# A change to a kernel

A Trainium2 kernel in raw Bass. Each change is traced through the code before it is run; then its result is given, and at the end why.

## The inputs

From the reference program:

~~~python
D_MODEL = 1024
BATCH = 1
SEQ = 512
DEPTH = 2
GRID_W = 64
CTX_LEN = 256
Q_BLOCK = 128
EPS = 1e-6
ROPE_BASE = 10000.0
H_A = 8
Q_LORA = 384
KV_LORA = 256
NOPE_A = 64
ROPE_A = 32
V_A = 64
H_B = 4
DH_B = 64
V_B = 2 * DH_B
D_FF = 2816
CONV_W = 3
QKV_B = H_B * 2 * DH_B
IN_W = Q_LORA + KV_LORA + ROPE_A + 3 * QKV_B + 2 * D_MODEL
A_HEADS = 8
HEAD_DIM = 64
A_WIDTH = A_HEADS * HEAD_DIM
IDX_HEADS = 4
IDX_DIM = 64
TOPK_MAX = 256
ATTN_SCALE = HEAD_DIM ** -0.5
IDX_SCALE = (IDX_DIM ** -0.5) * (IDX_HEADS ** -0.5)
ROPE_THETA = 500000.0
ROT_DIM = HEAD_DIM // 4
B_HEADS = 4
B_DK = 32
B_DV = 64
B_KWIDTH = B_HEADS * B_DK
B_VWIDTH = B_HEADS * B_DV
GATE_RANK = 16
GATE_TAU = 16.0
CHUNK = 64
POOL_WINDOWS = (2, 4, 8, 16)
C_GROUPS = 4
C_GROUP_DIM = 64
C_WIDTH = C_GROUPS * C_GROUP_DIM
MIX_WIDTH = A_WIDTH + B_VWIDTH + C_WIDTH
IN_WIDTH = sum(SPLIT_SIZES)
CONV_WIDTH = 3
_drawn_inputs = setup_inputs
def setup_inputs(seed=0):
    out = dict(first_inputs(seed))
    for name, value in second_inputs(seed + 1).items():
        if name != "x":
            out[name + "_2"] = value
    return out
def setup_inputs(seed=0):
    import zlib
    import numpy as np
    out = dict(_drawn_inputs(seed))
    spreads = {}
    factors = {'g_mix': 5.568,
     'g_ffn': 3.047,
     'g_q': 8.0,
     'g_kv': 8.0,
     'lam_q1': 4.593,
     'lam_k1': 4.801,
     'lam_q2': 4.577,
     'lam_k2': 5.167,
     'g_sub': 4.843,
     'conv_b': 4.653,
     'b_gate_2': 8.0,
     'gla_norm_g_2': 5.886,
     'norm2_g_2': 2.749,
     'conv_b_2': 6.677,
     'final_norm_g_2': 2.842}
    for name, (base, spread) in spreads.items():
        noise = np.random.default_rng([zlib.crc32(name.encode()), seed]).standard_normal(out[name].shape)
        drawn = base * np.exp(spread * noise) if base else spread * noise
        out[name] = __import__('jax').numpy.asarray(drawn.astype(out[name].dtype))
    for name, factor in factors.items():
        out[name] = (out[name] * factor).astype(out[name].dtype)
    return out
~~~

## The kernel

This version passes the check below. Parts that the changes do not touch are left out, as marked.

~~~python
import math
import numpy as np
import concourse.bass as bass
import concourse.mybir as mybir
from concourse.alu_op_type import AluOpType as ALU
P = 128
D = 1024
DC = D // P
CTX, SEQ = 256, 512
TOK = CTX + SEQ
LAYERS = 2
EPS = 1e-6
H_A, NOPE, ROPE_A, V_A = 8, 64, 32, 64
QK_A = NOPE + ROPE_A
Q_LORA, KV_LORA = 384, 256
H_B, DH_B = 4, 64
F = 2816
FC = F // P
GRID_W = 64
ROPE_BASE = 10000.0
MODS = 6 * DC
# ... lines 22 to 29 left out
PAD = max(POOL_WINDOWS)
HALVES = (256, 128, 64, 32, 16)
QT = SEQ // P
NORM_BANK = 7
TILE_COLS = P
SLAB_TILES = 8
SLAB = SLAB_TILES * TILE_COLS
RAW_SLOTS, SPLIT_SLOTS = 2, 2
ACC_BANKS = 4
NEG = -1e30
TAKEN = -3e38
BANK = 512
# ... lines 42 to 61 left out
COLS, NCOLS = param_columns()
LORA_SLABS, UP_A_SLABS = 6, H_A * QK_A // P // 2 + 1 + 1
MIX_SLABS = LORA_SLABS + H_B + UP_A_SLABS + H_B + 4 + 3 * DC
OUT_SLABS = DC
FFN_SLABS = 2 * FC + 3 * DC
HALF = FC // 2
BOTH_DOWN = HALF * DC // SLAB_TILES
BOTH_SLABS = 2 * (2 * HALF + BOTH_DOWN)
APART = CTX + 2
WIDE = APART + SEQ
# ... lines 72 to 75 left out
ADA_GROUPS = ([(0, m) for m in range(2 * DC)], [(0, m) for m in range(2 * DC, MODS)],
              [(1, m) for m in range(2 * DC, MODS)], [(1, m) for m in range(2 * DC)])
ADA_VECTORS = (2, 2, 1, 2)
ADA_SLOTS = (16, 2, 2, 4)
ADA_AFTER = {**{n: 2 for n in range(2, 8)}, 8: 1, 9: 1, **{n: 2 for n in range(10, 15)}, 21: 5, 22: 3}
DOWN_AT = [MIX_SLABS + OUT_SLABS + 2 * HALF + half * (2 * HALF + BOTH_DOWN) for half in range(2)]
# ... lines 82 to 84 left out
    return sum(len(range(slot, len(tiles), slots)) for tiles, slots in zip(ADA_GROUPS[:group], ADA_SLOTS) if slot < slots)
# ... lines 86 to 88 left out
    def add(self, k=1):
        self.n += k
        return self
    def now(self, back=0, times=1):
        v = (self.n - back) * times
        return v if self.i is None else self.i * (self.per * times) + v
# ... lines 95 to 99 left out
class Loop:
    def __init__(self, eng, turns, *counts):
        self.fori, self.turns, self.counts = eng.Fori(0, turns), turns, counts
    def __enter__(self):
        i = self.fori.__enter__()
        for c, per in self.counts:
            c.enter(i, per)
        return i
    def __exit__(self, *e):
        self.fori.__exit__(*e)
        for c, _ in self.counts:
            c.leave(self.turns)
def groups_of(l):
    return [(0, CTX), (CTX, SEQ)] if l == 0 else [(CTX, SEQ)]
BOTH = [(0, CTX), (CTX, SEQ)]
LAT = [(CTX, SEQ)]
def roped(tiles):
    events, pending = [], None
    for name, groups, rope in tiles:
# ... lines 119 to 128 left out
    G = groups_of(l)
    events = [e for m in range(3) for e in tile_of(("cq", m), G)]
    events += [e for m in range(2) for e in tile_of(("ckv", m), BOTH)] + tile_of(("kr", 0), BOTH)
    events += [("norm", "squares", None)] + tile_of(("dq", 0), G) + [("rot", ("kr", 0), None)] + tile_of(("dq", 1), G)
    events += [("norm", "sums", None), ("rot", ("dq", 0), None)] + tile_of(("dq", 2), G)
    events += [("norm", "spread", None), ("rot", ("dq", 1), None)] + tile_of(("dq", 3), G) + [("rot", ("dq", 2), None)]
# ... lines 135 to 138 left out
    G = groups_of(l)
    after = {("qr", 0): ("dq", 3), ("qr", 1): ("qr", 0), ("qn", 0): ("qr", 1)}
# ... lines 141 to 150 left out
    steps = steps_of(l)
# ... lines 152 to 193 left out
MIX_ORDER = (6, 7, 0, 1, 2, 3, 4, 5)
IN2_AT = [LAYERS * (MIX_SLABS + OUT_SLABS) + BOTH_SLABS + FFN_SLABS + l * (IN2_SLABS + OUT_SLABS + FFN_SLABS)
          for l in range(LAYERS)]
POOL_SLABS = [range(n + 5, n + 20) for n in IN2_AT]
# ... lines 198 to 203 stand in the diff
    ctx = ExitStack()
    with ctx:
# ... lines 206 to 219 left out
        mod = sb("mod", [P, LAYERS, MODS, 2])
        gain = sb("gain", [P, 2, DC, 2])
# ... lines 222 to 230 left out
        KB = 1024
        def ph(name, kb, shape, dt=F32):
            return sb(name, shape, dt, at=PH + int(kb * KB))
        FW = 48 + -(-2 * HALF * WIDE * 4 // 32) * 32 / KB
# ... lines 235 to 241 left out
        h_hl = ph("h_hl", 0, [P, 2, DC, TOK], F32R)
        M = 48
        SEQS = (TOK, SEQ)
# ... lines 245 to 267 left out
        def chunks(name, l, places):
# ... lines 269 to 274 left out
        unB = [[ph(f"unB{l}{i}", a + w * i, [P, SEQS[l]]) for i in range(2)] for l, a, w in ((0, 60, 3), (1, 131, 2))]
        gate_b = [[ph(f"gate_b{l}{i}", a + w * i, [P, SEQS[l]]) for i in range(2)] for l, a, w in ((0, 138, 3), (1, 135, 2))]
# ... lines 277 to 283 stand in the diff
        h2 = ph("h2", 0, [P, 2, DC, SEQ], F32R)
        g_hl = ph("g_hl", 32, [P, 2, FC, SEQ], F32R)
        FT = 32 + 2 * FC * 2
# ... lines 287 to 291 left out
        h2w = ph("h2w", 0, [P, 2, DC, TOK], F32R)
        gw_hl = ph("gw_hl", 48, [P, 2, HALF, WIDE], F32R)
# ... lines 294 to 300 stand in the diff
        qi = ph("qi", 56, [P, 2, SEQ])
# ... lines 302 to 310 left out
        sumR = [ph(f"sumR{i}", FT + 14.5 + 2 * i, [P, SEQ]) for i in range(2)]
# ... lines 312 to 340 left out
        ps = ctx.enter_context(nc.psum_tensor("ps", [P, 8, BANK], F32))
        def col(name, j=0, w=1, rows=slice(0, P)):
            a, _ = COLS[name]
            return par[rows, a + j:a + j + w]
        def banks(b, n):
            return ps[:, b:b + 2, :].rearrange("p b n -> p (b n)")[:, 0:n]
        def sem(name):
            return ctx.enter_context(nc.semaphore(name))
# ... lines 349 to 352 left out
        slab_used = sem("slab_used")
        acc_ready = sem("acc_ready")
# ... lines 355 to 361 left out
        acc_taken = sem("acc_taken")
        sq_ready = sem("sq_ready")
        sq_summed = sem("sq_summed")
# ... lines 365 to 374 left out
        x_loaded = sem("x_loaded")
        x_ready = sem("x_ready")
# ... lines 377 to 402 left out
        pool_ready = sem("pool_ready")
# ... lines 404 to 409 stand in the diff
        gl_scaled = sem("gl_scaled")
# ... lines 411 to 416 left out
        def _(sp):
# ... lines 418 to 472 left out
        def _(pe):
            slab, res, sq, hl = Count(), Count(), Count(), Count()
            items, outs, norms, added = Count(), Count(), Count(), Count()
            def open_slab():
                slab.add()
                pe.wait_ge(split_done, slab.now())
                return split[:, (slab.n - 1) % SPLIT_SLOTS]
            owner = {}
            def open_acc(n, bank=None):
                res.add()
                if bank is not None:
                    if bank in owner:
                        pe.wait_ge(acc_taken, owner[bank])
                    owner[bank] = res.n
                    return ps[:, bank, 0:n]
                if res.n > ACC_BANKS or res.i is not None:
                    pe.wait_ge(acc_taken, res.now(back=ACC_BANKS))
                return ps[:, (res.n - 1) % ACC_BANKS, 0:n]
            def product(o, w, t, a, first, last):
                wh, wl = (w[:, j, t * P:(t + 1) * P] for j in range(2))
# ... lines 493 to 506 stand in the diff
                nc.tensor.matmul(o, col(perm, 0, P), src, start=True, stop=True).then_inc(acc_ready, 1)
            def norm(segs, sums, heads=1):
                tiles = norm_sums(segs, sums, heads)
                norm_spread(0, tiles, heads)
# ... lines 511 to 530 left out
            def norm_spread(first, count, heads=1, signal=rstd_spread):
                pe.wait_ge(rstd_ready, norms.now())
                for t in range(count):
                    j = first + t
                    for h in range(heads):
                        n = P // heads
                        mm = nc.tensor.matmul(ps[h * n:(h + 1) * n, ACC_BANKS + t // QT, (t % QT) * P:(t % QT + 1) * P],
                                              rstd[:, j * heads + h:j * heads + h + 1].to_broadcast([P, n]),
                                              col("ident", 0, P), start=True, stop=True)
                mm.then_inc(signal, 1)
            def wait_hl(n):
                hl.add(n)
                pe.wait_ge(hl_ready, hl.now())
# ... lines 544 to 547 left out
            def lambdas():
                pe.wait_ge(loaded, 32)
                pe.wait_ge(v_lam, LAYERS)
# ... lines 551 to 568 stand in the diff
                    names = [events[0][1], next(n for _, n, _ in events if n != events[0][1])]
                    first = [[g for kind, n, g in events if kind == "gemm" and n == name] for name in names]
# ... lines 571 to 574 left out
                for kind, name, g in events:
                    if kind == "gemm":
                        t0, K, opens, closes, last = weight(name)
# ... lines 578 to 593 left out
                    elif kind == "gate":
# ... lines 595 to 597 left out
                        nc.tensor.matmul(o, col(f"w_gate{layer}", 0, P, r), wi_rows[r, :], start=True, stop=True,
                                         tile_position=(GATE_ROW, 0)).then_inc(acc_ready, 1)
                    else:
                        rotate(perm(name), src(name), at["kgw" if name == "ki" else name])
            def ropes_of(l):
                tiles = {"kr": lambda m: kr[l][:, CTX:TOK], "qr": lambda m: qr[l][:, m, SEQS[l] - SEQ:],
                         "dq": lambda m: dq[l][:, m, SEQS[l] - SEQ:], "dk": lambda m: dk[l][:, m, CTX:TOK]}
# ... lines 605 to 611 stand in the diff
                    if what == "sums":
                        placed["tiles"] = norm_sums([(3, own_tokens(l, G)), (2, BOTH)], sumL[l])
                    elif what == "spread":
                        norm_spread(0, placed["tiles"])
                def act(name):
                    if name[0] in ("qr", "qn"):
                        return from_first(cq_hl[l], l)
                    return cols(ckv_hl[l] if name[0] == "kn" else h_hl)
# ... lines 620 to 653 left out
            def from_first(t, l):
                def of(k, g):
                    c = g[0] - (TOK - SEQS[l])
                    return t[:, 0, k, c:c + g[1]], t[:, 1, k, c:c + g[1]]
                return of
# ... lines 659 to 794 left out
            def mixed(l):
# ... lines 796 to 799 left out
                def gate():
                    w = open_slab()
                    for g in G:
                        gemm(w, 0, DC, cols(h_hl), g, g == G[-1])
# ... lines 804 to 823 left out
                for _ in range(2, DC):
                    gate()
# ... lines 826 to 845 stand in the diff
                    w, o = open_slab(), open_acc(SEQ)
                    for k in range(DC):
                        if n == 0 and k == 0:
                            wait_hl(DC - 1)
# ... lines 850 to 858 stand in the diff
                    mm.then_inc(slab_used, 1)
            def ffn(n, raised=False):
                if raised:
# ... lines 862 to 890 stand in the diff
# ... lines 891 to 893 left out
# ... lines 894 to 903 stand in the diff
                            for o, g in zip(os, BOTH):
                                mm = product(o, w, t % SLAB_TILES, wide(k, g), k == 0, k == HALF - 1)
# ... lines 906 to 912 stand in the diff
                    gemm(w, 0, DC, cols(h2w), g, g == BOTH[-1])
            def in2(l):
                src = {"qa": qa, "ka": ka, "qi": qi}
# ... lines 916 to 919 left out
                first = res.n
# ... lines 921 to 1033 left out
            def mixed2(l):
# ... lines 1035 to 1041 stand in the diff
                if l == 0:
# ... lines 1043 to 1050 left out
            for l in range(LAYERS):
                in2(l)
                gla(l)
# ... lines 1054 to 1067 stand in the diff
                res.add()
                if closes:
                    slab.add()
                    act.wait_ge(slab_used, slab.now())
                else:
                    acc.add()
                    act.wait_ge(acc_ready, acc.now())
                return ps[:, (res.n - 1) % ACC_BANKS if bank is None else bank, 0:n]
            def bring(dst, src, func=copy, closes=False, **kw):
                nc.scalar.activation(dst, src, func, **kw).then_inc(acc_taken, 1)
                if closes:
                    split_high()
            def split_high():
                n = cut.n
                cut.add()
                if n >= N_SLABS:
                    return
                act.wait_ge(raw_ready[n % RAW_SLOTS], n // RAW_SLOTS * 16 + 16)
                if n >= SPLIT_SLOTS:
                    act.wait_ge(slab_used, n - SPLIT_SLOTS + 1)
                nc.scalar.activation(split[:, n % SPLIT_SLOTS, 0, :], raw[:, n % RAW_SLOTS, :], copy).then_inc(hi_split, 1)
            def pass_slab():
                slab.add()
                act.wait_ge(slab_used, slab.now())
                split_high()
            def step(ins):
# ... lines 1094 to 1105 stand in the diff
                        dst = ring[squared.n % 2]
                        if squared.n > 2:
                            act.wait_ge(sq_summed, squared.now(back=2))
                    nc.scalar.activation(dst[:, c], src(k), ACT.Square).then_inc(sq_ready, 1)
            def roots(n, first=0):
                norms.add()
# ... lines 1112 to 1117 stand in the diff
                xm = x[:, m, CTX:TOK]
                if gains is not None:
                    nc.scalar.activation(h2[:, 0, m, :], xm, ACT.Identity, scale=gains(m)).then_inc(hi_ready, 1)
                for i, scale in enumerate(scales):
                    dst = sumR[i]
                    if m:
                        squared.add()
                        dst = sqR[squared.n % 2]
# ... lines 1126 to 1155 left out
            def settle(l, kind, name, g, bank=None):
# ... lines 1157 to 1164 left out
                else:
# ... lines 1166 to 1177 left out
                    else:
                        bring(d, o, closes=closes)
# ... lines 1180 to 1190 stand in the diff
                        silu_c(1)
# ... lines 1192 to 1271 left out
            def mixed(l):
# ... lines 1273 to 1280 left out
                def gate(m):
                    if m >= 2:
                        act.wait_ge(merge_done, merges.now() + m - 1)
                    nc.scalar.activation(ga[l][:, m, :], ga[l][:, m, :], ACT.Sigmoid).then_inc(gate_ready, 1)
                    for g in G:
                        bring(gate_b[l][m % 2][:, own(g)], take(g[1], g == G[-1]), ACT.Sigmoid, closes=g == G[-1])
# ... lines 1287 to 1310 left out
                for k in range(DC - 2, DC):
# ... lines 1312 to 1334 stand in the diff
                    j = m % 2
                    full.add()
                    convs.add()
                    act.wait_ge(full_ready, full.now(back=2))
# ... lines 1339 to 1363 left out
            def down(gains, scales, turns):
                if turns:
                    act.dma_start(pos[:, :], pos_in).then_inc(rope_in, 16)
                for m in range(DC):
# ... lines 1368 to 1370 left out
                    if turns and m in (4, 5):
                        angs.add()
                        act.wait_ge(ang_ready, angs.now())
                        table = (sin_t, cos_t)[m - 4]
# ... lines 1375 to 1383 stand in the diff
                    convs.add()
                    act.wait_ge(full_ready, full.now(back=2))
# ... lines 1386 to 1390 left out
                    nc.scalar.activation(saw[:, :], caw[:, :], ACT.Silu).then_inc(silu_done, 1)
# ... lines 1392 to 1398 stand in the diff
                    for m in range(DC):
# ... lines 1400 to 1407 stand in the diff
                dsts = {"qa": qa, "ka": ka, "qi": qi, "rb": rb}
# ... lines 1409 to 1411 left out
                def gemm(name):
# ... lines 1413 to 1558 left out
        def _(dve):
# ... lines 1560 to 1621 left out
            def wait_spread():
                spreads.add()
                dve.wait_ge(rstd_spread, spreads.now())
# ... lines 1625 to 1636 left out
            def norm(segs, sums, ring, un):
                inverse([seg[0:3] for seg in segs], sums, ring)
                scale_rows(segs, un)
            def scale_rows(segs, un):
                at, j, last = 0, 0, None
                for K, groups, _, src, gains, shift, dst in segs:
                    c = span(groups)
                    for k in range(K):
# ... lines 1645 to 1647 left out
                        for g in groups:
                            cg = slice(g[0], g[0] + g[1])
                            ins = nc.vector.scalar_tensor_tensor(u[:, cg], src(k, cg), gains(k, g),
                                                                 spread(ACC_BANKS, at + (g[0] - c.start) // P, g[1]),
                                                                 ALU.mult, ALU.mult)
                        ins.then_inc(full_ready, 1)
# ... lines 1654 to 1657 left out
                        last = (u[:, c], dst(k, c), shifts)
# ... lines 1659 to 1664 stand in the diff
                    nc.vector.scalar_tensor_tensor(h2[:, 1, m, :], x[:, m, CTX:TOK], gains(m), h2[:, 0, m, :].bitcast(F32),
# ... lines 1666 to 1696 left out
            def pair(t):
                return lambda k, c: (t[:, 0, k, c], t[:, 1, k, c])
            def lat_col(g):
                return slice(0, 1) if g[0] == CTX else slice(1, 2)
# ... lines 1701 to 1717 left out
            def add_bias(group):
                dve.wait_ge(ada_used, ada.now())
                (l, m), n = ADA_GROUPS[group][0], len(ADA_GROUPS[group])
                tiles = mod[:, l, m:m + n, :]
                nc.vector.tensor_tensor(tiles, tiles, col(f"b_ada{l}", m, n).unsqueeze(2).to_broadcast([P, n, 2]), ALU.add)\
                    .then_inc(mod_ready, 1)
                dve.wait_ge(mod_ready, group + 1)
# ... lines 1725 to 1743 left out
            def gains_of(l, j):
                m = DC * (1 + 3 * j)
                name = ("g_mix", "g_ffn")[j]
                v(nc.vector.scalar_tensor_tensor(gain[:, j, :, :], mod[:, l, m:m + DC, :], 1.0,
                                                 col(f"{name}{l}", 0, 2 * DC).rearrange("p (k v) -> p k v", v=2),
                                                 ALU.add, ALU.mult))
# ... lines 1750 to 1760 left out
            def turn(l, name):
# ... lines 1762 to 1770 left out
                else:
                    dst, tab = dk[l][:, m, CTX:TOK], ropeB[l]
                dve.wait_ge(acc_taken, res.now())
                rope(dst, rot[l][k % 2][:, :], tab[:, 0, :], tab[:, 1, :]).then_inc(rot_done, 1)
            def settle(l, kind, name, g):
# ... lines 1776 to 1778 left out
# ... lines 1779 to 1789 stand in the diff
                brief = [seg[0:3] for seg in segs]
# ... lines 1791 to 1864 left out
            def mixed(l):
# ... lines 1866 to 1873 left out
                def gate():
                    split_low()
                    res.add(len(G))
# ... lines 1877 to 1914 left out
# ... lines 1915 to 1932 stand in the diff
                v(nc.vector.tensor_scalar(dst[:, 0:n], u[:, 0:n], wc(0), at(b), ALU.mult, ALU.add))
# ... lines 1934 to 1942 stand in the diff
                w, b = COLS[f"conv_w{l}"][0], COLS[f"conv_b{l}"][0]
                for m in range(FC):
# ... lines 1945 to 1947 left out
                    dve.wait_ge(acc_taken, res.now())
                    conv(ca, ua[j], n, w, b, 2 * FC, m).then_inc(conv_done, 1)
                    split_low()
                    res.add()
# ... lines 1952 to 1958 stand in the diff
# ... lines 1959 to 1961 left out
            def take_scaled(dst, slab, factors):
                res.add()
# ... lines 1964 to 1977 stand in the diff
# ... lines 1978 to 1980 left out
                for m in range(FC):
# ... lines 1982 to 1985 left out
                    if m == 0:
                        copied.add()
                        dve.wait_ge(rs_ready, copied.now())
                    take_scaled(ua[j][:, 2:SEQ + 2], FFN2_AT[l] + 2 * m, rs_up[:, :])
                    conv(ca, ua[j], SEQ, w, b, FC, m).then_inc(conv_done, 1)
                    split_low()
                    take_scaled(ub[j][:, 0:SEQ], FFN2_AT[l] + 2 * m + 1, rs_up[:, :])
# ... lines 1993 to 2011 stand in the diff
                    res.add(2)
                    dve.wait_ge(acc_taken, res.now())
                    conv(caw, uaw[j], WIDE, w, b, 2 * FC, m).then_inc(conv_done, 1)
# ... lines 2015 to 2022 left out
                for half in range(2):
# ... lines 2024 to 2028 left out
                    group = 2 + half
                    free_place()
                    dve.wait_ge(c_ready, group + 1)
                    some = len(ADA_GROUPS[group]) // DC
                    for m in range(DC):
                        ada_tiles(group, m * some, some)
# ... lines 2035 to 2045 stand in the diff
# ... lines 2046 to 2224 left out
            def mixed2(l):
# ... lines 2226 to 2234 left out
                    nc.vector.tensor_tensor(mix[:, 4 + k, :], unG[k][:, :], rb[:, k, :], ALU.mult).then_inc(full_ready, 1)
# ... lines 2236 to 2242 stand in the diff
                if l == 0:
# ... lines 2244 to 2264 left out
            def split_low(n):
                pool.wait_ge(hi_split, n + 1)
                nc.gpsimd.tensor_tensor(split[:, n % SPLIT_SLOTS, 1, :], raw[:, n % RAW_SLOTS, :],
                                        split[:, n % SPLIT_SLOTS, 0, :].bitcast(F32), ALU.subtract).then_inc(split_done, 1)
# ... lines 2269 to 2401 left out
    def span(c0, n=P):
# ... lines 2403 to 2416 left out
        for half in range(2):
# ... lines 2418 to 2429 left out
        c0 = Q_LORA + KV_LORA + ROPE_A
# ... lines 2431 to 2433 left out
        parts = {"qn": np.ascontiguousarray(uq[:, :, 0:NOPE]).reshape(Q_LORA, -1),
                 "qr": np.ascontiguousarray(uq[:, :, NOPE:]).reshape(Q_LORA, -1)}
# ... lines 2436 to 2440 left out
        slab([t for j in range(H_A // 2) for t in rows(kn, span(j * P))])
# ... lines 2442 to 2448 left out
        def gate(m):
            slab(rows(w, span(c0 + D + m * P)))
# ... lines 2451 to 2467 left out
        parts = np.zeros((D, P), np.float32)
# ... lines 2469 to 2472 left out
        for c0 in (2644, 2772, 1860, 1988, 2372, 2500):
# ... lines 2474 to 2512 left out
~~~

## The check

Each version is built for the chip and then run in the instruction-level simulator with its race detector on. The run must end, and the outputs must be finite and agree with the reference within bounds. A version can fail by a data race, a semaphore race, a deadlock, NaN or inf, wrong values, a read of memory that it has not written, or a refusal by the build. The simulator fills memory that was never written with NaN and refuses most reads of bytes that still belong to an earlier tile.

## Change 1, to the kernel above

~~~diff
--- before.py
+++ after.py
@@ -198,6 +198,7 @@
 OUT2_AT = [n + IN2_SLABS for n in IN2_AT]
 FFN2_AT = [n + OUT_SLABS for n in OUT2_AT]
 DOWN1_AT = IN2_AT[0] - 3 * DC
+OUT1_AT = [MIX_SLABS, 2 * MIX_SLABS + OUT_SLABS + BOTH_SLABS]
 DOWN2_AT = [n + 2 * FC for n in FFN2_AT]
 def build(nc, wstream, ada_w, c_in, params, x_in, rope_tab, pos_in, cnt_in, out):
     from contextlib import ExitStack
@@ -277,7 +278,6 @@
         y_a, y_b = ([[ph(f"{n}{l}{i}", at[l][i], [P, SEQS[l]]) for i in range(2)] for l in range(LAYERS)]
                     for n, at in (("y_a", ((144, 51), (139, 141))), ("y_b", ((48, 54), (143, 145)))))
         m_hl = [ph(f"m_hl{l}", 0, [P, 2, DC, SEQS[l]], F32R) for l in range(LAYERS)]
-        evo = [ph(f"evo{i}", 119 + 2 * i, [P, SEQ]) for i in range(4)]
         sumN = [ph(f"sumN{i}", M + 15 * i, [P, TOK]) for i in range(2)]
         sqN = [ph(f"sqN{i}", M + 3 + 3 * i, [P, TOK]) for i in range(2)]
         unN = [ph(f"unN{i}", M + 9 + 3 * i, [P, TOK]) for i in range(2)]
@@ -294,7 +294,7 @@
         uaw, ubw = ([ph(f"{n}{i}", FW + (2 * i + j) * 3.0625, [P, WIDE + 2]) for i in range(2)]
                     for j, n in enumerate(("uaw", "ubw")))
         caw, cbw, saw = (ph(n, FW + 12.25 + 3.03125 * j, [P, WIDE]) for j, n in enumerate(("caw", "cbw", "saw")))
-        evw = [ph(f"evw{i}", FW + 12.25 + 2 * i, [P, SEQ]) for i in range(4)]
+        sumD, sqD = ph("sumD", FW + 12.25, [P, TOK]), [ph(f"sqD{i}", FW + 15.28125 + 3.03125 * i, [P, TOK]) for i in range(2)]
         qa = ph("qa", 32, [P, 4, SEQ])
         ka = ph("ka", 40, [P, 4, SEQ])
         va = ph("va", 48, [P, QT, 512])
@@ -404,6 +404,7 @@
         g_step = sem("g_step")
         stored = sem("stored")
         final_ready = sem("final_ready")
+        part_ready = sem("part_ready")
         raised_spread = sem("raised_spread")
         rs_ready = sem("rs_ready")
         tab_made = sem("tab_made")
@@ -493,14 +494,14 @@
                 nc.tensor.matmul(o, wh, a[0], start=first, stop=False)
                 nc.tensor.matmul(o, wh, a[1], start=False, stop=False)
                 return nc.tensor.matmul(o, wl, a[0], start=False, stop=last)
-            def gemm(w, t0, K, act, g, closes, bank=None):
+            def gemm(w, t0, K, act, g, closes, bank=None, signal=acc_ready):
                 o = open_acc(g[1], bank)
                 for k in range(K):
                     mm = product(o, w, t0 + k, act(k, g), k == 0, k == K - 1)
                 if closes:
                     mm.then_inc(slab_used, 1)
                 else:
-                    mm.then_inc(acc_ready, 1)
+                    mm.then_inc(signal, 1)
             def rotate(perm, src, after, bank=None):
                 pe.wait_ge(acc_taken, after)
                 o = open_acc(SEQ, bank)
@@ -551,18 +552,36 @@
                 o = open_acc(2 * LAYERS)
                 nc.tensor.matmul(o, col("ones", 0, P), lam_p[:, :, :].rearrange("p l j -> p (l j)"), start=True, stop=True)\
                     .then_inc(acc_ready, 1)
-            def first_two(groups, act, order=range(DC), before_last=None):
+            def first_two(groups, act):
                 ws = [open_slab() for _ in groups]
                 accs = [[open_acc(g[1]) for g in gs] for gs in groups]
-                for n, k in enumerate(order):
-                    if n == 6 and before_last is not None:
-                        before_last()
+                for k in range(DC):
                     wait_hl(1)
                     for w, os, gs in zip(ws, accs, groups):
                         for o, g in zip(os, gs):
-                            mm = product(o, w, k, act(k, g), n == 0, n == DC - 1)
+                            mm = product(o, w, k, act(k, g), k == 0, k == DC - 1)
+                            if k == DC - 1:
+                                mm.then_inc(slab_used if g == gs[-1] else acc_ready, 1)
+            def two_products(groups, act, order=range(DC), between=None):
+                ws, accs, early = [], [], DC - 2
+                for s in range(2):
+                    ws.append(open_slab())
+                    accs.append([open_acc(g[1]) for g in groups])
+                    for n in range(early):
+                        if s == 0:
+                            wait_hl(1)
+                        for o, g in zip(accs[s], groups):
+                            product(o, ws[s], order[n], act(order[n], g), n == 0, False)
+                if between is not None:
+                    between()
+                for s in range(2):
+                    for n in range(early, DC):
+                        if s == 0:
+                            wait_hl(1)
+                        for o, g in zip(accs[s], groups):
+                            mm = product(o, ws[s], order[n], act(order[n], g), False, n == DC - 1)
                             if n == DC - 1:
-                                mm.then_inc(slab_used if g == gs[-1] else acc_ready, 1)
+                                mm.then_inc(slab_used if g == groups[-1] else part_ready, 1)
             def project(events, weight, act, perm, src, fresh=False, norm_step=None, layer=None, at=None):
                 at, w = dict(at or {}), None
                 if fresh:
@@ -605,7 +624,10 @@
                 return (lambda name: "perm_a" if name[0] in ("kr", "qr") else "perm_b"), lambda name: tiles[name[0]](name[1])
             placed = {}
             def mla(l):
-                norm([(DC, BOTH)], sumN)
+                if l == 0:
+                    norm([(DC, BOTH)], sumN)
+                else:
+                    chunk_norm(BOTH, sumD)
                 G = groups_of(l)
                 perm, src = ropes_of(l)
                 def step(what):
@@ -826,20 +848,25 @@
                     w = open_slab()
                     branch_a(w)
                     branch_b(w)
-                first_two([G, G], from_first(m_hl[l], l))
+                two_products(G, from_first(m_hl[l], l))
                 for _ in range(2, DC):
                     w = open_slab()
                     for g in G:
-                        gemm(w, 0, DC, from_first(m_hl[l], l), g, g == G[-1])
-            def raised_sums(i, adds):
+                        gemm(w, 0, DC, from_first(m_hl[l], l), g, g == G[-1], signal=part_ready)
+            def chunk_sums(sums, tiles, adds, first=0):
                 norms.add()
                 added.add(adds)
                 pe.wait_ge(var_ready, norms.now(back=1))
                 pe.wait_ge(sq_summed, added.now())
-                for t in range(QT):
-                    mm = nc.tensor.matmul(ps[:, NORM_BANK, i * QT + t:i * QT + t + 1], sumR[i][:, t * P:(t + 1) * P],
-                                          col("ones"), start=t == 0, stop=t == QT - 1)
+                for n, t in enumerate(tiles):
+                    mm = nc.tensor.matmul(ps[:, NORM_BANK, first + n:first + n + 1], sums[:, t * P:(t + 1) * P],
+                                          col("ones"), start=n == 0, stop=n == len(tiles) - 1)
                 mm.then_inc(sums_ready, 1)
+            def chunk_norm(groups, sums, first=0):
+                tiles = [(c0 - first) // P + t for c0, n in groups for t in range(n // P)]
+                sq.add(DC * len(groups))
+                chunk_sums(sums, tiles, (DC - 1) * len(groups))
+                norm_spread(0, len(tiles))
             def raised_products(two):
                 sq.add(2 * DC if two else DC)
                 for n in range(3):
@@ -850,9 +877,9 @@
                         elif n == 0 and k == DC - 1:
                             wait_hl(1)
                         elif n == 1 and k == 1:
-                            raised_sums(0, 2 * DC - 3 if two else DC - 1)
+                            chunk_sums(sumR[0], range(QT), 2 * DC - 3 if two else DC - 1)
                         elif n == 1 and k == 4 and two:
-                            raised_sums(1, 1)
+                            chunk_sums(sumR[1], range(QT), 1, QT)
                         elif n == 2 and k == 0:
                             norm_spread(0, 2 * QT if two else QT, signal=raised_spread)
                         mm = product(o, w, k, own(h2)(k, (0, SEQ)), k == 0, k == DC - 1)
@@ -862,29 +889,34 @@
                     raised_products(False)
                     gemm(open_slab(), 0, DC, own(h2), (0, n), True)
                 else:
-                    norm([(DC, [(0, n)])], sumN)
+                    chunk_norm(LAT, sumN[0], CTX)
                     first_two([[(0, n)]] * 2, own(h2))
                     for _ in range(2):
                         gemm(open_slab(), 0, DC, own(h2), (0, n), True)
                 with Loop(pe, FC // 2 - 1, (slab, 4), (res, 4)):
                     for _ in range(4):
                         gemm(open_slab(), 0, DC, own(h2), (0, n), True)
-                wait_hl(FC)
                 act = own(g_hl)
-                with Loop(pe, 2, (slab, 12), (res, 4)):
-                    for _ in range(4):
-                        o = open_acc(n)
-                        for k in range(FC):
-                            if k % SLAB_TILES == 0:
-                                w = open_slab()
-                            mm = product(o, w, k % SLAB_TILES, act(k, (0, n)), k == 0, k == FC - 1)
-                            if k % SLAB_TILES == SLAB_TILES - 1 or k == FC - 1:
-                                mm.then_inc(slab_used, 1)
+                for m in range(DC):
+                    o = open_acc(n)
+                    for k in range(FC):
+                        if m == 0:
+                            wait_gated(k, FC)
+                        if k % SLAB_TILES == 0:
+                            w = open_slab()
+                        mm = product(o, w, k % SLAB_TILES, act(k, (0, n)), k == 0, k == FC - 1)
+                        if k % SLAB_TILES == SLAB_TILES - 1 or k == FC - 1:
+                            mm.then_inc(slab_used, 1)
+            def wait_gated(k, chunks):
+                if k == 0:
+                    wait_hl(chunks - 2)
+                elif k >= chunks - 2:
+                    wait_hl(1)
             def wide(k, g):
                 c = 0 if g[0] == 0 else APART
                 return gw_hl[:, 0, k, c:c + g[1]], gw_hl[:, 1, k, c:c + g[1]]
             def ffn_both():
-                norm([(DC, BOTH)], sumN)
+                chunk_norm(BOTH, sumN[0])
                 for half in range(2):
                     if half == 0:
                         first_two([BOTH, BOTH], cols(h2w))
@@ -894,10 +926,11 @@
                     with Loop(pe, HALF // 2, (slab, 4), (res, 8)):
                         for _ in range(4):
                             up_slab()
-                    wait_hl(HALF)
                     for m in range(DC):
                         os = [open_acc(g[1]) for g in BOTH]
                         for k in range(HALF):
+                            if m == 0:
+                                wait_gated(k, HALF)
                             t = m * HALF + k
                             if t % SLAB_TILES == 0:
                                 w = open_slab()
@@ -906,7 +939,7 @@
                                 if g == BOTH[-1] and t % SLAB_TILES == SLAB_TILES - 1:
                                     mm.then_inc(slab_used, 1)
                                 elif k == HALF - 1:
-                                    mm.then_inc(acc_ready, 1)
+                                    mm.then_inc(part_ready, 1)
             def up_slab():
                 w = open_slab()
                 for g in BOTH:
@@ -1035,7 +1068,7 @@
                 pe.wait_ge(o_taken, outs.now())
                 tiles = norm_sums([(1, [(0, SEQ)])] * 2, sumG, heads=2)
                 act = lambda k, g: (mix_hl[k][:, 0, :], mix_hl[k][:, 1, :])
-                first_two([LAT, LAT], act, MIX_ORDER, lambda: norm_spread(0, tiles, heads=2))
+                two_products(LAT, act, MIX_ORDER, lambda: norm_spread(0, tiles, heads=2))
                 for _ in range(2, DC):
                     gemm(open_slab(), 0, DC, act, (0, SEQ), True)
             for l in range(LAYERS):
@@ -1054,14 +1087,12 @@
                 dsa(l)
                 mixed2(l)
                 ffn(SEQ, raised=True)
-            sq.add(DC)
-            raised_sums(0, DC - 1)
-            norm_spread(0, QT)
+            chunk_norm(LAT, sumR[0], CTX)
         @block.scalar
         def _(act):
             res, acc, slab, sq, full = Count(), Count(), Count(), Count(), Count()
             norms, squared, rots, items, outs = (Count() for _ in range(5))
-            xs, merges, steps, idx, spreads = Count(4), Count(), Count(), Count(), Count()
+            merges, steps, idx, spreads = (Count() for _ in range(4))
             cut = Count()
             copy = ACT.Copy
             def take(n, closes, bank=None):
@@ -1094,12 +1125,10 @@
                 steps.add()
                 ins.then_inc(a_step, 1)
                 act.wait_ge(a_step, steps.now())
-            def squares(src, chunks, groups, first, ring, ready=None):
+            def squares(src, chunks, groups, first, ring):
                 act.wait_ge(acc_taken, res.now())
                 c = span(groups)
                 for k in range(chunks):
-                    if ready is not None:
-                        act.wait_ge(x_ready, ready(k))
                     dst = first
                     if k:
                         squared.add()
@@ -1112,6 +1141,16 @@
                 act.wait_ge(var_ready, norms.now())
                 r = rstd[:, first:first + n]
                 nc.scalar.activation(r, r, ACT.Sqrt).then_inc(root_ready, 1)
+            def square_part(m, g, sums, ring, first=0):
+                res.add()
+                act.wait_ge(acc_taken, res.now())
+                dst = sums
+                if m:
+                    squared.add()
+                    dst = ring[squared.n % 2]
+                    act.wait_ge(sq_summed, squared.now(back=2))
+                nc.scalar.activation(dst[:, g[0] - first:g[0] - first + g[1]], x[:, m, g[0]:g[0] + g[1]], ACT.Square)\
+                    .then_inc(sq_ready, 1)
             def raise_chunk(m, gains, scales):
                 res.add()
                 act.wait_ge(acc_taken, res.now())
@@ -1180,11 +1219,14 @@
             def mla(l):
                 G = groups_of(l)
                 first = TOK - SEQS[l]
-                act.wait_ge(x_ready, xs.now())
+                if l == 0:
+                    act.wait_ge(x_ready, 4)
+                    squares(lambda k: x[:, k, :], DC, BOTH, sumN[0], sqN)
+                roots(TOK // P)
+                if l:
+                    split_high()
                 act.dma_start(ropeA[l][:, :, :], rope_tab[:, 0:2, :]).then_inc(rope_in, 16)
                 act.dma_start(ropeB[l][:, :, :], rope_tab[:, 2:4, :]).then_inc(rope_in, 16)
-                squares(lambda k: x[:, k, :], DC, BOTH, sumN[0], sqN)
-                roots(TOK // P)
                 highs(DC, lambda k: unN[k % 2], lambda k: h_hl[:, 0, k, :], BOTH, lambda k, g: mod[:, l, k, which(g)])
                 for n, (kind, name, g) in enumerate(lora_events(l)):
                     if l == 0 and n == 2 * len(G):
@@ -1312,23 +1354,20 @@
                     merged_high(l, k)
                 merges.add(DC)
                 for m in range(DC):
+                    if m < DC - 1:
+                        pass_slab()
+                    else:
+                        slab.add()
                     for g in G:
-                        residual_term(evo, g[1], g == G[-1], mod[:, l, 2 * DC + m, which(g)])
+                        square_part(m, g, sumN[0], sqN, first)
             def merged_high(l, k):
                 act.wait_ge(merge_done, merges.now() + k + 1)
                 nc.scalar.activation(m_hl[l][:, 0, k, :], ga[l][:, k, :], copy).then_inc(hi_ready, 1)
             def which(g):
                 return slice(0, 1) if g[0] == CTX else slice(1, 2)
-            def residual_term(buf, n, closes, gate):
-                xs.add()
-                o = take(n, closes)
-                act.wait_ge(x_ready, xs.now(back=4))
-                dst = buf[(xs.n - 1) % 4][:, 0:n]
-                bring(dst, o, ACT.Identity, closes=closes, scale=gate)
             def ffn(l, n):
-                act.wait_ge(x_ready, xs.now())
-                squares(lambda k: x[:, k, CTX:TOK], DC, [(0, n)], sumN[0], sqN)
                 roots(n // P)
+                split_high()
                 highs(DC, lambda k: unN[k % 2], lambda k: h2[:, 0, k, :], [(0, n)],
                       lambda k, g: mod[:, l, 3 * DC + k, 0:1])
                 for m in range(FC):
@@ -1375,9 +1414,8 @@
                         nc.scalar.activation(table[:, :], table[:, :], ACT.Sin).then_inc(trig_ready, 1)
             angs = Count()
             def ffn_both(l):
-                act.wait_ge(x_ready, xs.now())
-                squares(lambda k: x[:, k, :], DC, BOTH, sumN[0], sqN)
                 roots(TOK // P)
+                split_high()
                 highs(DC, lambda k: unN[k % 2], lambda k: h2w[:, 0, k, :], BOTH, lambda k, g: mod[:, l, 3 * DC + k, which(g)])
                 def tile(m, j):
                     full.add()
@@ -1392,7 +1430,6 @@
                     act.wait_ge(full_ready, full.now())
                     nc.scalar.activation(gw_hl[:, 0, m, :], cbw[:, :], copy).then_inc(hi_ready, 1)
                 for half in range(2):
-                    act.wait_ge(x_ready, xs.now())
                     for m in range(HALF):
                         tile(m, m % 2)
                     silu_c(2 + half)
@@ -1400,8 +1437,16 @@
                         for t in range(m * HALF, (m + 1) * HALF):
                             if t % SLAB_TILES == SLAB_TILES - 1 and t < DC * HALF - 1:
                                 pass_slab()
-                        for g in BOTH:
-                            residual_term(evw, g[1], m == DC - 1 and g == BOTH[-1], mod[:, l, 5 * DC + m, which(g)])
+                        if half == 0:
+                            res.add(len(BOTH))
+                            if m == DC - 1:
+                                pass_slab()
+                                act.wait_ge(acc_taken, res.now())
+                        else:
+                            if m == DC - 1:
+                                slab.add()
+                            for g in BOTH:
+                                square_part(m, g, sumD, sqD)
             convs = Count()
             def in2(l):
                 act.dma_start(cnt[:, :, :], cnt_in).then_inc(rope_in, 16)
@@ -1659,6 +1704,19 @@
                         j += 1
                     at += (c.stop - c.start) // P
                 low(*last)
+            def add_part(m, g, sums, ring, first=0):
+                sqs.add()
+                if m:
+                    c = slice(g[0] - first, g[0] - first + g[1])
+                    added.add()
+                    dve.wait_ge(sq_ready, sqs.now())
+                    nc.vector.tensor_tensor(sums[:, c], sums[:, c], ring[added.n % 2][:, c], ALU.add).then_inc(sq_summed, 1)
+                    dve.wait_ge(sq_summed, added.now())
+            def chunk_norm(seg):
+                reciprocal_roots([seg[0:3]])
+                split_low()
+                wait_spread()
+                scale_rows([seg], unN)
             def raised_low(m, gains, sums):
                 if gains is not None:
                     dve.wait_ge(hi_ready, his.add().now())
@@ -1779,11 +1837,14 @@
                 elif closes_slab(name, g):
                     split_low()
             def mla(l):
-                gains_of(l, 0)
-                norm([(DC, BOTH, D, lambda k, c: x[:, k, c], lambda k, g: gain[:, 0, k, lat_col(g)],
-                       lambda k, g: mod[:, l, k, lat_col(g)], pair(h_hl))], sumN, sqN, unN)
+                seg = (DC, BOTH, D, lambda k, c: x[:, k, c], lambda k, g: gain[:, 0, k, lat_col(g)],
+                       lambda k, g: mod[:, l, k, lat_col(g)], pair(h_hl))
                 if l == 0:
+                    gains_of(l, 0)
+                    norm([seg], sumN, sqN, unN)
                     free_place()
+                else:
+                    chunk_norm(seg)
                 tables.add(32)
                 dve.wait_ge(rope_in, tables.now())
                 segs = lora_segments(l)
@@ -1915,18 +1976,16 @@
                 for k in range(DC - 2, DC):
                     merged_low(k)
                 merges.add(DC)
+                gains_of(l, 1)
+                if l == 0:
+                    dve.wait_ge(x_loaded, 16)
                 for m in range(DC):
-                    for j, g in enumerate(G):
-                        if g == G[-1]:
+                    for g in G:
+                        closes = g == G[-1]
+                        take_residual(m, g, mod[:, l, 2 * DC + m, lat_col(g)], OUT1_AT[l] + m if closes else None)
+                        if closes and m < DC - 1:
                             split_low()
-                        if l == 0 and m == j == 0:
-                            dve.wait_ge(x_loaded, 16)
-                        residual(evo[(m * len(G) + j) % 4], g, m)
-            def residual(buf, g, m):
-                res.add()
-                dve.wait_ge(acc_taken, res.now())
-                xm = x[:, m, g[0]:g[0] + g[1]]
-                nc.vector.tensor_tensor(xm, xm, buf[:, 0:g[1]], ALU.add).then_inc(x_ready, 1)
+                        add_part(m, g, sumN[0], sqN, TOK - SEQS[l])
             def conv(dst, u, n, w, b, taps, m):
                 at = lambda c: par[:, c + m:c + m + 1]
                 wc = lambda t: at(w + t * taps)
@@ -1934,9 +1993,8 @@
                 v(nc.vector.scalar_tensor_tensor(dst[:, 0:n], u[:, 1:n + 1], wc(1), dst[:, 0:n], ALU.mult, ALU.add))
                 return nc.vector.scalar_tensor_tensor(dst[:, 0:n], u[:, 2:n + 2], wc(2), dst[:, 0:n], ALU.mult, ALU.add)
             def ffn(l, n):
-                gains_of(l, 1)
-                norm([(DC, [(0, n)], D, lambda k, c: x[:, k, CTX:TOK], lambda k, g: gain[:, 1, k, 0:1],
-                       lambda k, g: mod[:, l, 3 * DC + k, 0:1], pair(h2))], sumN, sqN, unN)
+                chunk_norm((DC, [(0, n)], D, lambda k, c: x[:, k, CTX:TOK], lambda k, g: gain[:, 1, k, 0:1],
+                            lambda k, g: mod[:, l, 3 * DC + k, 0:1], pair(h2)))
                 v(nc.vector.tensor_tensor(gain[:, 0, :, 0], col("g_final", 0, DC), col("norm10", 0, DC), ALU.mult))
                 for t in ua + ub:
                     v(nc.vector.memset(t[:, 0:n + 2:n + 1], 0.0))
@@ -1952,7 +2010,7 @@
                     dve.wait_ge(acc_taken, res.now())
                     v(conv(cb, ub[j], n, w + FC, b + FC, 2 * FC, m))
                     gated(m, cb[:, 0:n])
-                down(DOWN1_AT, lambda m: mod[:, l, 5 * DC + m, 0:1], lambda m: gain[:, 0, m, 0:1], 2, True)
+                down(DOWN1_AT, l, lambda m: gain[:, 0, m, 0:1], 2, True)
             def gated(m, other):
                 n = SEQ
                 silus.add()
@@ -1964,14 +2022,17 @@
                 dve.wait_ge(slab_used, slab + 1)
                 nc.vector.tensor_tensor(dst, ps[:, (res.n - 1) % ACC_BANKS, :], factors, ALU.mult).then_inc(acc_taken, 1)
                 dve.wait_ge(acc_taken, res.now())
-            def take_residual(m, slab, gate):
+            def take_residual(m, g, gate, slab):
                 res.add()
-                dve.wait_ge(slab_used, slab + 1)
-                o, xm = ps[:, (res.n - 1) % ACC_BANKS, :], x[:, m, CTX:TOK]
+                if slab is None:
+                    dve.wait_ge(part_ready, parts.add().now())
+                else:
+                    dve.wait_ge(slab_used, slab + 1)
+                o, xm = ps[:, (res.n - 1) % ACC_BANKS, 0:g[1]], x[:, m, g[0]:g[0] + g[1]]
                 if gate is None:
                     ins = nc.vector.tensor_tensor(xm, xm, o, ALU.add)
                 else:
-                    ins = nc.vector.scalar_tensor_tensor(xm, o, gate(m), xm, ALU.mult, ALU.add)
+                    ins = nc.vector.scalar_tensor_tensor(xm, o, gate, xm, ALU.mult, ALU.add)
                 ins.then_inc(acc_taken, 1)
                 dve.wait_ge(acc_taken, res.now())
             def ffn2(l):
@@ -1993,19 +2054,18 @@
                     gated(m, ub[j][:, 0:SEQ])
                 last = l == LAYERS - 1
                 down(DOWN2_AT[l], None, None if last else (lambda m: col(f"norm1{l + 1}", m)), 1, not last)
-            def down(first, gate, gains, sums, turns):
+            def down(first, l, gains, sums, turns):
                 for m in range(DC):
                     split_low(2)
-                    take_residual(m, first + 3 * m + 2, gate)
+                    take_residual(m, LAT[0], None if l is None else mod[:, l, 5 * DC + m, 0:1], first + 3 * m + 2)
                     split_low()
                     raised_low(m, gains, sums)
                     if turns and m < 4:
                         (angles, reduced, sine_angles, cosine_angles)[m]()
-            copied = Count()
+            copied, parts = Count(), Count()
             def ffn_both(l):
-                gains_of(l, 1)
-                norm([(DC, BOTH, D, lambda k, c: x[:, k, c], lambda k, g: gain[:, 1, k, lat_col(g)],
-                       lambda k, g: mod[:, l, 3 * DC + k, lat_col(g)], pair(h2w))], sumN, sqN, unN)
+                chunk_norm((DC, BOTH, D, lambda k, c: x[:, k, c], lambda k, g: gain[:, 1, k, lat_col(g)],
+                            lambda k, g: mod[:, l, 3 * DC + k, lat_col(g)], pair(h2w)))
                 w, b = COLS[f"conv_w{l}"][0], COLS[f"conv_b{l}"][0]
                 def tile(m, j, chunk):
                     split_low()
@@ -2035,11 +2095,18 @@
                         for t in range(m * HALF, (m + 1) * HALF):
                             if t % SLAB_TILES == SLAB_TILES - 1 and t < DC * HALF - 1:
                                 split_low()
-                        for j, g in enumerate(BOTH):
-                            if m == DC - 1 and g == BOTH[-1]:
-                                split_low()
-                            residual(evw[2 * (m % 2) + j], g, m)
-                    add_bias(group)
+                        if m == DC - 1:
+                            add_bias(group)
+                            if half:
+                                gains_of(l + 1, 0)
+                        for g in BOTH:
+                            closes = m == DC - 1 and g == BOTH[-1]
+                            take_residual(m, g, mod[:, l, 5 * DC + m, lat_col(g)],
+                                          DOWN_AT[half] + BOTH_DOWN - 1 if closes else None)
+                            if half:
+                                add_part(m, g, sumD, sqD)
+                    if half == 0:
+                        split_low()
             lim, two_pi, big, c1 = 3.1415925, 2 * math.pi, 1.5 * 2.0 ** 23, 6.28125
             def angles():
                 a, n = cos_t[:, :], sin_t[:, :]
@@ -2236,7 +2303,7 @@
                 for k in (4, 5):
                     mix_low(k)
                 for m in range(DC):
-                    take_residual(m, OUT2_AT[l] + m, None)
+                    take_residual(m, LAT[0], None, OUT2_AT[l] + m)
                     split_low()
                     raised_low(m, lambda m: col(f"norm2{l}", m), 1)
             for l in range(LAYERS):
~~~

### Trace

1. Hunks in order.
 - OUT1_AT added. evo and evw removed. sumD/sqD placed at FW+12.25. Semaphore part_ready added.
 - PE: gemm gets a signal. first_two is simplified and two_products added. mla(1) uses chunk_norm. The out products signal part_ready. raised_sums becomes chunk_sums/chunk_norm. ffn unrolls its down product. wait_gated splits the hl_ready wait. ffn_both and mixed2 follow.
 - ACT: xs dropped, square_part added, rope DMAs moved behind roots, residual_term removed, split_high placed after roots.
 - DVE: add_part and chunk_norm added, residual replaced by take_residual on groups, gains_of and add_bias moved.

2. Space. FW: WIDE = 258+512 = 770; 2\*11\*770\*4 = 67760, rounded to 67776, so FW = 48+66.1875 = 114.1875. sumD is FW+12.25..15.25, sqD0 15.28..18.28, sqD1 18.31..21.31. These are exactly the places of caw, cbw and saw, so the reserved extent does not grow.

3. Do sumD/sqD overwrite live gating data? ACT's first square_part of half 1 waits `acc_taken` for a down result. DVE gives that after a PE product that waited for hl_ready 9+1+1 = 11. Each of those is raised by DVE's `low`, the last reader of cbw, after the gating multiply, the last reader of saw. Ordered. Half 0 writes neither buffer, so its removed x_ready wait guarded only evw. The ada slots' addresses are not printed.

4. Do sumN/sqN, at 48..57, hit live data in the out phase? m_hl[0] takes 2\*8\*768\*4 = 48 KiB and ends at 48. y_b0[0], y_a0[1] and y_b0[1] lie at 48, 51 and 54. ACT writes sumN[0] only after an out result is taken, and that product needed all eight merged chunks. Merging has consumed the y buffers by then. Layer 1's y buffers lie at 139 and up.

5. part_ready counts. Layer 0 out: group (0,256) increments part_ready, (256,512) slab_used; DVE passes a slab number only for the closing group. That gives 8 parts. ffn_both: t = 11m+10; t%8 == 7 needs 3m ≡ 5 mod 8, so m = 7, t = 87. Hence 15 part_ready and one slab_used per half. DVE's `closes` is m = 7 with BOTH[-1], slab DOWN_AT[half]+10, wait +1. Layer 1 out gives only slab_used. Totals agree. OUT1_AT[1] = 2\*MIX+OUT+BOTH also fits the stream order behind IN2_AT.

6. Can acc_taken increments from ACT and DVE mix? Out phase: DVE's first increment follows a product that needed all merges, and these consumed ACT's last y_b. Half 0: ACT adds 16 to res, then `act.wait_ge(acc_taken, res.now())` at m = 7, before half 1's brings. Half 1 and out: every square_part waits for its own result. No wait can be met by the wrong engine's increment.

7. Split counts. Out, ACT: seven pass_slab, then slab.add, with split_high after roots; 8. DVE: seven split_low plus one in chunk_norm; 8. Half 0: t = 7,15,..,79 is 10, plus one at m = 7 on ACT and one on DVE at the end. Half 1: 10, plus one in mla(1) on both. Does the late split starve PE? PE's chunk_norm opens no slab, and the following products need it only after the spread. Roots precedes the split on ACT, while DVE's split_low follows reciprocal_roots, so no cycle appears.

8. Deadlock in the out loop, m = 0. PE finishes slab 0, then slab 1, with four accumulators in four banks. ACT waits slab_used, splits, then waits acc_taken. DVE takes g0; add_part only counts at m = 0; it takes g1 and then waits for the split. At m = 1, add_part waits sq_ready 3 of the phase, which ACT gives after pass_slab. That needs slab 1, finished without DVE's further help. Middle trip m = 4: PE's result 2m+1 needs result 2m-3 taken, two chunks back. The last trip has no pass and both sides skip the split.

9. Square ring. Per (m,g), m≥1, ACT advances squared and DVE added, so both choose the same slot; 14 for BOTH, 7 for LAT. ACT waits `squared.now(back=2)` before reusing a slot. PE waits (DC-1)\*len(groups) = 14 or 7 sq_summed. The m = 0 squares have no add of their own, but DVE's m = 1 add waits an sq_ready that includes them. LAT offsets: (256-256)//128 = 0, tiles 0..3; BOTH gives tiles 0..5.

10. Banks of the norm. PE writes bank 7 and banks 4,5 only after the last sq_summed, and so after earlier DVE reads; the last add waited for ACT as well. The sums start the bank once, and later columns find clear bits and overwrite, as the Trainium skill's PSUM page describes for start flags per bank.

11. two_products: slab 0 takes six k, slab 1 six, then two each. Do open groups clear each other's bits? `(res.n - 1) % ACC_BANKS` gives four distinct banks, each with one start. hl waits total 8. The spread still precedes the seventh wait, so mixed2 cannot block on chunks 4 and 5. slab_used order stays slab 0, then slab 1.

12. wait_gated: 9+1+1 = 11 and 20+1+1 = 22. Early PE work writes banks whose results are four back and taken. Its slabs were split by the up tiles, so no dependence runs backward. Unrolled ffn: 8\*3 = 24 slabs, 8 results, equal to the two old turns.

13. Moved reads. add_bias at m = 7 follows that trip's ada_tiles; gains_of(1,0) needs group 3, tiles 0..15 of layer 1, just biased. gains_of(l,1) uses the group that also holds the out gates. lat_col equals which. ACT's rope DMAs now follow roots, hence var_ready, hence PE's read of sumD. x written by DVE is read by ACT behind acc_taken.

14. Operands: scalar_tensor_tensor has one PSUM tensor, one SBUF tensor and a [P,1] SBUF scalar; legal on VectorE. `first` in ACT's mixed is bound in left-out lines, as are reciprocal_roots and any other x_ready waiters; no guess is made.

15. No fault found. The riskiest access is PE's read of sumD in mla(1) over the old gating scratch, closed by sq_summed on one side and var_ready on the other. The forecast is a pass, with the remaining risk in unprinted addresses and names.

Verdict before the run: it passes the check (chance of passing: 79 in 100).

### Result

The version passed the check. It also gave the right result on a Trainium2 chip.

## Why change 1 passed

A near version failed with a semaphore race:

~~~text
SemaphoreRace: Activation (I-15895) increments semaphore 129:acc_taken from 212 to 213 and is not ordered after DVE (I-20906)'s wait for it >= 211, which can be met by DVE (I-20904) (incremented it to 211) and also by this update: on hardware the wait may pass after either.
~~~

From that version to this one:

~~~diff
--- before.py
+++ after.py
@@ -1442,4 +1442,5 @@
                             if m == DC - 1:
                                 pass_slab()
+                                act.wait_ge(acc_taken, res.now())
                         else:
                             if m == DC - 1:
~~~

The weak place is the end of half 0 in `ffn_both`. DVE now takes all 16 down results and raises `acc_taken`, then ACT resumes raising the same semaphore with its half 1 `bring` calls. PE may run four results ahead (`res.now(back=ACC_BANKS)`), so the bank of result 213 needs only 209 taken. ACT's `pass_slab()` waits for `slab_used`, which says PE has finished, and for `raw_ready` on the next slab; neither says that DVE has read.

The near version lacked `act.wait_ge(acc_taken, res.now())`. Its message shows ACT raising `acc_taken` from 212 to 213 with nothing ordering that after DVE's wait for 211 or after the increments that this wait counted. That wait could then pass on ACT's increment instead of DVE's own. Likely 211 and 212 are the two takes of m = 7 and 213 is ACT's first take of half 1; the message prints no source line.

With the line, ACT waits for the last take of half 0. DVE gives that increment after its wait for 211 in program order, so ACT's increment is ordered behind it. Half 1 and the out phase need no such line, since `square_part` waits for each result. The rule comes from the message; the ordering comes from the code.

The trace in hindsight. The forecast was right. Step 6 decided it: it quotes the wait at m = 7 and counts ACT's 16 results, which is the line that the near version lacks. Step 15 names another access, PE's read of sumD, as the riskiest.

Step 11 says "`(res.n - 1) % ACC_BANKS` gives four distinct banks"; that holds for layer 0's two groups only. With LAT alone, in layer 1 and `mixed2`, it opens two banks, each still with one start.

Step 12 says of the early down work that "Its slabs were split by the up tiles". That holds for the two slabs of `ffn_both`'s m = 0. In `ffn`, m = 0 uses three slabs, and with two split slots the third can be split only after PE has used the first; DVE's part of that split is in `down`, after the last gated chunk. PE needs that slab from k = 16, so its work there waits for the gating to end. The split needs only the first slab's `slab_used`, so there is still no cycle.

The counts 15 `part_ready` per half, t = 87, 14 and 7 adds, hl waits of 11 and 22, and 24 slabs recount correctly. Step 14 left `first`, `reciprocal_roots` and other `x_ready` waiters open, and step 3 left the ada slots' addresses; the pass settles these for the simulator, and the chip gave the right result.

To carry over. When a change moves PSUM takes from one engine to another on a shared counting semaphore, check each handover: the next engine's first increment must be ordered after the previous engine's waits or after the increments that those waits count. A wait on the producer's slab semaphore does not give that order where the producer may run ahead of the takes, as PE may here by four results.
